# A change to a kernel

A Trainium2 kernel in raw Bass. Each change is traced through the code before it is run; then its result is given, and at the end why.

## The inputs

From the reference program:

~~~python
D_MODEL = 1024
BATCH = 1
SEQ = 512
DEPTH = 1
N_META = 16
ATT_HEADS = 4
ATT_HEAD_DIM = 64
ATT_V_DIM = 2 * ATT_HEAD_DIM
REC_HEADS = 4
REC_DK = 128
REC_DV = 128
ATT_WIDTH = ATT_HEADS * ATT_V_DIM
REC_WIDTH = REC_HEADS * REC_DV
MIX_WIDTH = ATT_WIDTH + REC_WIDTH
COL_SIZES = (
    ATT_HEADS * 2 * ATT_HEAD_DIM,
    ATT_HEADS * 2 * ATT_HEAD_DIM,
    ATT_WIDTH,
    REC_HEADS * REC_DK,
    REC_HEADS * REC_DK,
    REC_WIDTH,
    REC_WIDTH,
)
IN_COLS = sum(COL_SIZES)
SPLIT_POINTS = tuple(int(v) for v in np.cumsum(COL_SIZES)[:-1])
Q_BLOCK = 128
REC_CHUNK = 64
ROPE_THETA = 10000.0
PEER_HEADS = 8
PEER_QUERY_DIM = 256
N_KEYS = 128
N_EXPERTS = N_KEYS * N_KEYS
PEER_TOPK = 16
PEER_BLOCK = 128
EPS = 1e-6
DEPTH_2 = 4
N_MIXERS = 3
EXPAND = 2
D_INNER = EXPAND * D_MODEL
POOL_WINDOWS = (2, 4, 8, 16)
N_POOL_GROUPS = len(POOL_WINDOWS)
POOL_GROUP = D_INNER // N_POOL_GROUPS
CONV_WIDTH = 3
N_HEADS = 16
QK_NOPE_DIM = 128
QK_ROPE_DIM = 64
Q_LORA_RANK = 384
def setup_inputs(seed=0):
    out = dict(first_inputs(seed))
    for name, value in second_inputs(seed + 1).items():
        if name != "x":
            out[name + "_2"] = value
    return out
def setup_inputs(seed=0):
    import zlib
    import numpy as np
    out = dict(_drawn_inputs(seed))
    spreads = {}
    factors = {'diff_lambda_k2': 4.173,
     'pool_norm_2': 2.777,
     'pool_scale_2': 3.941,
     'conv_norm_2': 2.79,
     'mla_norm_2': 8.0,
     'mla_q_norm_2': 8.0,
     'mla_kv_norm_2': 8.0,
     'final_norm_2': 2.795}
    for name, (base, spread) in spreads.items():
        noise = np.random.default_rng([zlib.crc32(name.encode()), seed]).standard_normal(out[name].shape)
        drawn = base * np.exp(spread * noise) if base else spread * noise
        out[name] = __import__('jax').numpy.asarray(drawn.astype(out[name].dtype))
    for name, factor in factors.items():
        out[name] = (out[name] * factor).astype(out[name].dtype)
    return out
~~~

## The kernel

This version passes the check below. Parts that the changes do not touch are left out, as marked.

~~~python
import math
from contextlib import ExitStack
import numpy as np
import concourse.bass as bass
from concourse import mybir
F32 = mybir.dt.float32
F32R = mybir.dt.float32r
BF16 = mybir.dt.bfloat16
PARTS = 3
BATCH = 8
I32 = mybir.dt.int32
U32 = mybir.dt.uint32
# ... lines 13 to 15 left out
P = 128
D = 1024
KD = D // P
T = 512
TT = T // P
M = 16
TM = T + M
# ... lines 23 to 25 left out
HEADS = 4
# ... lines 27 to 36 left out
QL, KL = 3, 2
# ... lines 38 to 56 left out
SLAB_AT, N_FIRST = _starts(_FIRST, 0)
# ... lines 58 to 77 left out
TILE_AT, N_TILES = _starts(
    (("ak", 4), ("aq", 4), ("rf", 4), ("av", 5), ("rq", 4), ("ri", 5), ("rg", 4), ("wo", 8), ("wq", 16), ("sk", 16),
     ("hid", KEYS), ("pin0", 32), ("pgrp0", 16), ("pout0", 8), ("cin", 64), ("cout", 8),
     ("mlat", 6), ("mz", 16), ("mqr", 8), ("mhead", 48), ("mout", 8),
     ("pin1", 32), ("pgrp1", 16), ("pout1", 8)), 0)
# ... lines 83 to 85 left out
    tiles = [("q", 0), ("k", 0), ("q", 1), ("k", 1)] + [("v", t) for t in range(TT)]
# ... lines 87 to 99 left out
def _weight_places(tile):
# ... lines 101 to 103 left out
    first = (QL + KL) * i + (QL if x == "k" else 0)
# ... lines 105 to 168 left out
NORM_I = {name: i for i, (name, _) in enumerate(NORMS)}
NORM_K = dict(NORMS)
NORM_AT, _ = _starts(NORMS, 0)
# ... lines 172 to 182 left out
CONST_AT, N_CONST = _starts(
    (("ident", P), ("rot", P), ("causal", P), ("iota", P), ("invfreq", 1), ("sign", 1)), 0)
# ... lines 185 to 192 left out
        self.eng, self.sem, self.n, self.i, self.per = eng, sem, 0, None, 0
# ... lines 194 to 200 left out
        self.i, self.per, self.start = i, per, self.n
# ... lines 202 to 205 left out
def build(nc, a):
    with ExitStack() as ctx:
        psA = ctx.enter_context(nc.psum_tensor("ring_banks", [P, 4, 512], F32))
        psB = ctx.enter_context(nc.psum_tensor("work_banks", [P, 4, 512], F32))
        psBf = psB[:, :, :].rearrange("p b n -> p (b n)")
# ... lines 211 to 225 left out
        def sem(name):
            return ctx.enter_context(nc.semaphore(name))
# ... lines 228 to 236 left out
        ident16 = halved("ident16", "mask16", P)
        causal16 = halved("causal16", "mask16", P, at=P)
# ... lines 239 to 248 left out
        ident = const[:, 0:P]
# ... lines 250 to 267 left out
        ri = region("ri", TT + 1, T)
# ... lines 269 to 271 left out
        mixed = raw[:, 0:KD * T].rearrange("p (k t) -> p k t", k=KD)
        mixed_lo = rounded("mixed_lo", "raw", KD, T)
        pairT = mixed[:, HEADS:2 * HEADS, :]
# ... lines 275 to 282 left out
        kT = region("kT", HEADS, TM)
        qT = region("qT", HEADS, T)
# ... lines 285 to 287 left out
        av = region("av", TT + 1, T)
        probs = region("probs", 2, TM)
        lgm = over("levels", place["ropt"], GLA_LEVELS + 1, P)
        wgt = region("wgt", TM)
        wT = region("wT", TT + 1, P)
# ... lines 293 to 299 left out
        assert top[0] <= place["av"]
# ... lines 301 to 385 left out
        def raw_parts(name, *columns):
            parts = [nc.alloc_sbuf_tensor_at(f"raw_{name}{i}", [P, n, T], F32R, offset=base + 4 * column)[:]
                     for i, (column, n) in enumerate(columns)]
            def raw(k):
                out = []
                for half in range(2):
                    x, n = half * KD + k, 0
                    for part, (_, size) in zip(parts, columns):
# ... lines 394 to 398 left out
        mix_raw = (place["kT"] + 63) // 64 * 64
# ... lines 400 to 421 left out
        s_ones = sem("ones_set")
        whr = sem("slab_hi_ready")
        split = sem("slab_split")
        split_v_ = sem("slab_split_by_vector")
        xsc = sem("normed_scaled")
        xhi = sem("normed_hi_ready")
# ... lines 428 to 433 stand in the diff
        z_h = sem("gated_split")
        p_vh = sem("v_hi_ready")
        p_vs = sem("v_split")
        loaded = [sem(f"slab{r}_loaded") for r in range(RING)]
        done = sem("tile_computed")
# ... lines 439 to 462 left out
        a_t = sem("att_weights_transposed")
        a_c = sem("att_weights_copied")
        a_o = sem("att_out")
        a_oc = sem("att_out_copied")
# ... lines 467 to 526 left out
        s_out = sem("output_written")
        block = ctx.enter_context(nc.Block())
        def slab(s):
            return whi[s % RING], wlo[s % RING]
        def normed(name, k):
            if name in STREAMED and name != "fin2":
# ... lines 533 to 539 stand in the diff
            return s + 1 - 2 * (s > SLAB_AT["sk"])
        def slab_in(eng, s, i=None, per=RING):
            eng.wait_ge(split_v_ if s in VECTOR_SLABS else split, at(LOW_N[s], i, per))
        @block.sync
        def _(sp):
            def load_slab(src, s, j, i=None):
                if s >= RING:
                    step = 0 if i is None else FREED[s] - FREED[s - RING]
                    sp.wait_ge(done, at(FREED[s - RING], i, step))
                piece = src[j] if i is None else src[bass.ds(i * RING + j, 1)].rearrange("o p n -> p (o n)")
                sp.dma_start(slot[s % RING], piece.rearrange("p (k m) -> p k m", k=8)).then_inc(loaded[s % RING], 16)
            def layer(name, n, first=True):
# ... lines 552 to 554 left out
                for s in range(s0, s0 + min(n, RING) if first else s0):
# ... lines 556 to 558 left out
                if name == "mout":
                    for x in range(RING, n):
                        last, k = OUT_ORDER[8 * (x - RING) + 7]
                        if k == 15:
                            sp.wait_ge(done, TILE_AT["mout"] + last + 1)
# ... lines 564 to 585 left out
            for name, n in _FIRST[1:]:
                layer(name, n)
                if name == "aq":
                    sp.wait_ge(done, TILE_AT["ak"] + 4)
# ... lines 590 to 599 left out
            def next_u(u, i=None):
                s = U_AT + RING + u
                if u < KEYS - RING:
                    sp.wait_ge(done, at(FREED[s - RING], i, 4))
# ... lines 604 to 658 left out
            for name, n in _SECOND:
                layer(name, n, first=name != "pin0")
                if name == "mlat":
                    sp.wait_ge(done, TILE_AT["cout"] + 8)
# ... lines 663 to 668 left out
        def _(pool):
# ... lines 670 to 675 left out
            def split_slabs(s0, n):
                with pool.Fori(0, n // RING) as i:
                    for r in range(RING):
                        split_slab(s0 + r, i)
                for s in range(s0 + n // RING * RING, s0 + n):
                    split_slab(s)
            def split_v(b, gi):
                for r in range(4):
# ... lines 684 to 690 stand in the diff
            pool.wait_ge(g_x, 1)
            pool.tensor_tensor(kd, kd, kk, ALU.mult).then_inc(g_q, 1)
            pool.wait_ge(g_x, 3)
            pool.tensor_tensor(qd, qd, q_rec, ALU.mult).then_inc(g_q, 1)
            split_slabs(SLAB_AT["wo"], SLAB_AT["sk"] - SLAB_AT["wo"])
            split_slabs(U_AT, AHEAD * TT)
# ... lines 697 to 702 left out
            split_slabs(SLAB_AT["mlat"], SLAB_AT["pin1"] - SLAB_AT["mlat"])
# ... lines 704 to 706 left out
        def _(pe):
            def norm(name, meta=False):
                n, k0, kn = NORM_I[name], NORM_AT[name], NORM_K[name]
                if n:
                    pe.wait_ge(msr, NORM_I["fin1"] if name == "pool0" else n)
                if name in STREAMED:
                    pe.wait_ge(squ, k0 + kn)
# ... lines 714 to 717 left out
                for k in range(kn):
                    pe.wait_ge(sqr, k0 + k + 1)
                    if meta:
                        pe.matmul(psB[:, 2, 0:M], ones, sq[:, (k0 + k) % 2, T:TM], start=(k == 0), stop=(k == kn - 1))
                    pe.matmul(psB[:, 3, :], ones, sq[:, (k0 + k) % 2, 0:T],
                              start=(k == 0), stop=(k == kn - 1)).then_inc(squ, 1)
            def spread_tokens(name):
                pe.wait_ge(n_f, STREAMED.index(name) + 1)
                for x in range(2 if name == "pool0" else 1):
                    for c in range(TT):
                        factor = token_rstd[:, x, c:c + 1].to_broadcast([P, P])
                        mm = pe.matmul(psB[:, 2 - x, c * P:(c + 1) * P], factor, ident, start=True, stop=True)
                mm.then_inc(n_sp, 1)
            def sum_heads(first, bank):
                for h in range(HEADS):
                    pe.wait_ge(h_sq, first + h + 1)
# ... lines 734 to 737 left out
            def spread_factor(h, bank):
                for c in range(TT):
                    factor = head_factor[:, h, c:c + 1].to_broadcast([P, P])
                    mm = pe.matmul(psB[:, bank, c * P:(c + 1) * P], factor, ident, start=True, stop=True)
                mm.then_inc(h_sp, 1)
            def free_bank(t, i=None, per=0):
                if t >= RING:
                    pe.wait_ge(out_, at(t - RING + 1, i, per))
                return psA[:, t % RING, :]
# ... lines 747 to 756 left out
            def first_tiles(name):
                s0, t0 = SLAB_AT[FIRST_OF[name]], TILE_AT[FIRST_OF[name]]
                for r in range(RAW_TILES[name]):
# ... lines 760 to 763 left out
                    for k in range(8):
# ... lines 765 to 771 left out
                        if k == 7:
                            mm.then_inc(done, 1)
# ... lines 774 to 777 left out
            def in_halves(bank, r, w, first, second, size, k):
                for part, x in ((1, 0), (0, 1), (0, 0)):
                    start, stop = k == 0 and part == 1, k == 7 and part + x == 0
                    pe.matmul(psA[:, bank, 0:TH], w[part], first[x], start=start, stop=stop)
                    mm = pe.matmul(psB[:, r, 0:size], w[part], second[x], start=start, stop=stop)
                return mm
            def first_tiles_of_all():
                s0 = SLAB_AT["ak"]
# ... lines 786 to 788 left out
                for k in range(8):
# ... lines 790 to 795 left out
                    if k == 7:
                        mm.then_inc(done, 1)
# ... lines 798 to 802 left out
                for r in range(1, 4):
# ... lines 804 to 808 left out
                    mm.then_inc(done, 1)
            def project8(name, n, x=(xh, xlo), between=None, fresh=None, done_tiles=0):
                s0, t0 = SLAB_AT[name], TILE_AT[name]
                def tiles(r0, count, i, first=0):
                    for r in range(r0, r0 + count):
                        slab_in(pe, s0 + first + r, i)
                        free_bank(t0 + first + r, i, 4)
                    for k in range(8):
                        if fresh and r0 == max(done_tiles - 4, 0) and i is None:
                            pe.wait_ge(fresh[0], fresh[1] + k + 1)
                        for r in range(r0, r0 + count):
                            w = pick(slab(s0 + r), k)
                            mm = product(pe, psA[:, (t0 + r) % RING, :], w, pick(x, k, slice(0, T)), k == 0, k == 7)
                            if k == 7:
                                mm.then_inc(done, 1)
# ... lines 824 to 836 left out
                first = 4 if fresh or between else 0
                if n - first >= 4 and (fresh or n > 4):
                    with pe.Fori(0, (n - first) // 4) as i:
                        for r in range(4):
                            tiles(r, 1, i, first)
            def project_with_meta(name):
# ... lines 843 to 845 left out
                for r in range(4):
# ... lines 847 to 851 left out
                    mm.then_inc(done, 1)
            def project16(name, x, ready, base=0):
                s0, t0 = SLAB_AT[name], TILE_AT[name]
                with pe.Fori(0, 2) as i:
                    for r in range(4):
# ... lines 857 to 864 left out
                        mm.then_inc(done, 1)
            def tokens_first(name, meta_bank, between):
                s0, t0 = SLAB_AT[name], TILE_AT[name]
                for r in range(4):
                    between(r)
                    slab_in(pe, s0 + r)
                    for t in range(TT + 1):
                        if r == 0 and t < TT:
                            free_bank(t0 + t)
                        bank = psA[:, (t0 + t) % RING, :] if t < TT else psB[0:M, meta_bank, :]
# ... lines 875 to 878 left out
                    mm.then_inc(done, 1 if r < 3 else 2)
# ... lines 880 to 898 left out
            tokens_first("av", 3, rotate_some)
# ... lines 900 to 902 left out
            pe.wait_ge(out_, TILE_AT["av"] + TT + 1)
            def filler(name, r, k0, k1):
                s0, t = SLAB_AT[name], TILE_AT[name] + r
                if k0 == 0:
                    pe.wait_ge(out_, t)
                bank = psA[:, 0, :]
                if name == "ri":
                    for k in range(k0, k1):
# ... lines 911 to 917 left out
                else:
                    slab_in(pe, s0 + r)
                    for k in range(k0, k1):
                        mm = product(pe, bank, pick(slab(s0 + r), k), pick((xh, xlo), k, slice(0, T)), k == 0, k == 7)
                if k1 == 8:
                    mm.then_inc(done, 1)
            def scores(n):
                h, i = divmod(n, TT)
# ... lines 926 to 944 stand in the diff
                pe.wait_ge(a_w, n + 1)
                if n:
# ... lines 947 to 953 stand in the diff
                if i == 0 and h:
                    pe.wait_ge(a_oc, h)
# ... lines 956 to 962 stand in the diff
                for pair in range(2):
                    if lv:
                        pe.wait_ge(g_c, 2 * lv + pair - 1)
                    for h in (2 * pair, 2 * pair + 1):
                        for c in range(TT):
                            keys = lev[lv % 2][:, h, c * P:(c + 1) * P]
                            late = keys.rearrange("p (b t) -> p b t", t=2 * half)[:, :, half:2 * half]
                            x = (h % 2 * TT + c) * P // 2
                            mm = pe.matmul(psA[:, 1 + pair, x:x + P // 2], keys, late, start=True, stop=True)
                    mm.then_inc(g_a, 1)
            def diagonal(heads):
                for h in heads:
                    pe.wait_ge(g_c, 2 * GLA_LEVELS + h - 1)
                    for c in range(TT):
                        mm = pe.matmul(psA[:, 1 + h % 2, c * P:(c + 1) * P], kk[:, h, c * P:(c + 1) * P],
                                       q_rec[:, h, c * P:(c + 1) * P], start=True, stop=True)
                    mm.then_inc(g_a, 1)
            def turn_keys(h):
                if h >= 2:
                    pe.wait_ge(g_k, h - 1)
                for c in range(TT):
                    mm = pe.transpose(psA[:, 1 + h % 2, c * P:(c + 1) * P], kd[:, h, c * P:(c + 1) * P], ident)
                mm.then_inc(g_t, 1)
            scores(0)
            for n in range(HEADS * TT):
# ... lines 988 to 993 stand in the diff
                    diagonal((0, 1))
                turn(n)
                if n + 1 < HEADS * TT:
                    scores(n + 1)
                else:
                    turn_keys(2)
                    turn_keys(3)
# ... lines 1001 to 1007 stand in the diff
                    pe.wait_ge(g_c, G_COPIES)
# ... lines 1009 to 1014 stand in the diff
                for h in range(HEADS):
                    if n == 0:
                        left, right = kdT[0:M, h, TT, :], ri[0:M, TT, h * P:(h + 1) * P]
                    else:
                        left, right = kdT[:, h, n - 1, :], ri[:, n - 1, h * P:(h + 1) * P]
# ... lines 1020 to 1024 left out
            pe.wait_ge(a_oc, HEADS)
            pe.wait_ge(g_s, TT)
            pe.wait_ge(g_q, 2)
            for h in range(HEADS):
                for c in range(TT):
                    o = psA[:, h, c * P:(c + 1) * P]
                    pe.matmul(o, ri[:, c, h * P:(h + 1) * P], pairT[:, h, c * P:(c + 1) * P], start=True, stop=False)
# ... lines 1032 to 1034 left out
            def attention_half(k):
                pe.wait_ge(m_h, k + 1)
                for r in range(4):
                    product(pe, psA[:, (t0 + r) % RING, :], pick(slab(s0 + r), k), pick((xh, mixed_lo), k), k == 0, False)
# ... lines 1039 to 1057 left out
            for r in range(4):
                for k in range(HEADS, 8):
                    pe.wait_ge(m_h, k + 1)
                    mm = product(pe, psA[:, (t0 + r) % RING, :], pick(slab(s0 + r), k), pick((xh, mixed_lo), k), False, k == 7)
                mm.then_inc(done, 1)
            for r in range(4, 8):
# ... lines 1064 to 1067 left out
                mm.then_inc(done, 1)
# ... lines 1069 to 1074 left out
            for tt in range(TT):
                for b in range(4):
# ... lines 1077 to 1081 left out
                    mm.then_inc(done, 1)
            def ahead_tile(u, i=None, per=4):
# ... lines 1084 to 1088 left out
                mm.then_inc(done, 1)
            for tt in range(TT):
# ... lines 1091 to 1099 left out
                pe.transpose(b[:, 0:P], sel[:, 0, :], ident)
                pe.transpose(b[:, P:2 * P], sel[:, 1, :], ident)
                pe.transpose(b[:, 2 * P:3 * P], gates.rearrange("p h k -> p (h k)"), ident).then_inc(p_tp, 1)
# ... lines 1103 to 1122 left out
            def out_bank(d):
                return psA[:, d, :] if d < 4 else psB[:, d - 4, :]
            def spread(g, gi, first=False):
                b = g % 2
                for r in range(4):
                    pe.wait_ge(p_w, at(4 * g + r + 1, gi, 8))
                    pe.wait_ge(p_vs, at(4 * g + r + 1, gi, 8))
                    for d in range(KD):
                        mm = product(pe, out_bank(d), pick((vhi[b], vlo[b]), r, slice(d * P, (d + 1) * P)),
                                     (ghi[:, b, :, r, :], glo[:, b, r, :]), first and r == 0, False)
# ... lines 1133 to 1145 left out
            spread(0, None, first=True)
# ... lines 1147 to 1152 left out
            def pool_layer(j):
# ... lines 1154 to 1158 left out
                with pe.Fori(0, 2) as i:
                    for r in range(4):
                        slab_in(pe, s0 + r, i)
                        for half in range(2):
# ... lines 1163 to 1168 left out
                            mm.then_inc(done, 1)
# ... lines 1170 to 1187 left out
            for t in range(8):
# ... lines 1189 to 1194 left out
                mm.then_inc(done, 1)
                if t:
                    rotate_queries(t - 1)
            def head_tile(j):
                ln, (x, i) = (lat_hi, lat_lo), HEAD_TILES[j]
                bank = psA[:, j % 2, :]
# ... lines 1201 to 1211 left out
                mm.then_inc(done, 1)
            def mla_scores(s):
                p, n = divmod(s, TT)
                keys, here = (n + 1) * P, slice(n * P, (n + 1) * P)
# ... lines 1216 to 1220 left out
                for e in range(2):
                    pe.matmul(psB[:, e, 0:keys], qh[:, (2 * p + e) % 4, here], kh[:, (2 * p + e) % 4, 0:keys], start=True, stop=False)
                for e in range(2):
                    rows = slice(64 * e, 64 * e + 64)
                    pe.matmul(psB[:, e, 0:keys], qrope[rows, p, here], ropek[rows, 0:keys], start=False, stop=False)
                for e in range(2):
                    mm = pe.matmul(psB[:, e, n * P:keys], ident16, causal16, start=False, stop=True)
                mm.then_inc(m_s, 1)
            def mla_turn(s):
# ... lines 1230 to 1235 left out
                for e in range(2):
                    for kb in range(n + 1):
                        mm = pe.transpose(psB[:, 2 + e, kb * P:(kb + 1) * P], mp[s % 2][:, e, kb * P:(kb + 1) * P], ident)
                mm.then_inc(m_t, 1)
            def mla_weigh(s):
# ... lines 1241 to 1246 left out
                for e in range(2):
                    for kb in range(n + 1):
                        mm = pe.matmul(psA[:, 2 + e, n * P:(n + 1) * P], vh[p // 2 % 2][:, kb, (2 * p + e) % 4, :],
# ... lines 1250 to 1252 left out
            def out_product(x):
# ... lines 1254 to 1265 left out
                mm = product(pe, psA[:, (tout + r) % RING, :], pick(slab(mout + x // 8), x % 8), pick((xx, mz_lo), k, slice(0, T)),
                             k == 0, k == 15)
                if k == 15:
                    mm.then_inc(done, 1)
# ... lines 1270 to 1297 left out
        def _(act):
            def slab_high(s, i=None, per=RING):
                act.wait_ge(loaded[s % RING], at(16 * (s // RING + 1), i, 16 * per // RING))
                act.activation(whi[s % RING], slot[s % RING], ACT.Copy).then_inc(whr, 1)
            def lat_squares(name, first):
                act.wait_ge(out_, TILE_AT["mlat"] + first + NORM_K[name])
                for k in range(NORM_K[name]):
                    x = NORM_AT[name] + k
                    act.wait_ge(squ, x - 1)
                    act.activation(sq[:, x % 2, 0:T], lat[:, first + k, :], ACT.Square).then_inc(sqr, 1)
# ... lines 1308 to 1319 left out
            def norm(name, ready=None, during=(), behind=(), takes=None, ahead=()):
                k0, kn = NORM_AT[name], NORM_K[name]
                for k in range(kn):
                    if k0 + k >= 2:
                        act.wait_ge(squ, k0 + k - 1)
# ... lines 1325 to 1328 left out
                    act.activation(sq[:, (k0 + k) % 2, 0:T], hT[:, k, :], ACT.Square).then_inc(sqr, 1)
# ... lines 1330 to 1341 left out
                def high(k):
                    act.wait_ge(xsc, SPLIT_AT[name] + k + 1)
                    act.activation(xh[:, k, :], normed(name, k), ACT.Copy).then_inc(xhi, 1)
# ... lines 1345 to 1367 left out
                if name == "mix":
                    act.wait_ge(xm_s, 1)
                    act.activation(xmh, xm[:, 0:KD, :], ACT.Copy).then_inc(xm_h, 1)
# ... lines 1371 to 1373 left out
            def take_scaled(name, dst, r, func=ACT.Copy):
                act.wait_ge(scl, SCALED_AT[name] + r + 1)
                act.activation(dst, psA[:, (TILE_AT[FIRST_OF[name]] + r) % RING, :], func).then_inc(out_, 1)
            def take(dst, t, i=None, per=0, func=ACT.Copy, rows=P, bank=None):
                act.wait_ge(done, at(t + 1, i, per))
                act.activation(dst, psA[0:rows, t % RING if bank is None else bank, :], func).then_inc(out_, 1)
            def take_key(r):
                act.wait_ge(scl, SCALED_AT["mix"] + r + 1)
                act.activation(kraw[:, r, 0:M], psB[:, r, TH:TH + M], ACT.Copy)
                act.activation(kraw[:, r, M:M + TH], psA[:, r, 0:TH], ACT.Copy)
                act.activation(kraw[:, r, M + TH:TM], psB[:, r, 0:TH], ACT.Copy).then_inc(out_, 1)
# ... lines 1385 to 1391 left out
            for r in range(4):
                take(qraw[:, r, :], TILE_AT["aq"] + r)
                slab_high(SLAB_AT["rf"] + r)
                if r == 1:
                    act.activation(late[:, 0, :, 0:TH], xh[:, :, TH:T].bitcast(F32), ACT.Copy).then_inc(late_h, 1)
                if r == 2:
                    act.activation(late[:, 0, :, TH:TH + M], xmh.bitcast(F32), ACT.Copy).then_inc(late_h, 1)
            for r in range(4):
                act.wait_ge(done, TILE_AT["rf"] + r + 1)
                act.activation(kk[:, r, 0:TH], psA[:, (TILE_AT["rf"] + r) % RING, 0:TH], ACT.Sigmoid)
                act.activation(kk[:, r, TH:TM], psB[:, r, 0:TH + M], ACT.Sigmoid).then_inc(out_, 1)
                slab_high(SLAB_AT["av"] + r)
            act.wait_ge(s_f, 1)
            act.activation(cum, cum, ACT.Ln).then_inc(s_g, 1)
            for r in range(3):
                slab_high(SLAB_AT["rq"] + r)
# ... lines 1408 to 1413 stand in the diff
                i = n % TT
                keys = M + (i + 1) * P
                act.wait_ge(a_m, n + 1)
# ... lines 1417 to 1424 stand in the diff
                t = TILE_AT[name] + r
                if name == "ri":
                    take(ri[:, r, :] if r < TT else ri[0:M, TT, :], t, rows=P if r < TT else M, bank=0)
                else:
                    take((q_rec if name == "rq" else gate)[:, r, :], t, bank=0)
            def take_keys(h):
                act.wait_ge(g_t, h + 1)
                act.activation(kdT[:, h, 0:TT, :], psA[:, 1 + h % 2, :].rearrange("p (a b) -> p a b", b=P), ACT.Copy).then_inc(g_k, 1)
# ... lines 1433 to 1443 stand in the diff
                act.wait_ge(a_t, n + 1)
# ... lines 1445 to 1451 stand in the diff
                    take_keys(2)
# ... lines 1453 to 1461 stand in the diff
                        slab_high(SLAB_AT["ri"] + r)
                    elif (name, r) == ("ri", TT):
                        for x in range(RING):
                            slab_high(SLAB_AT["rg"] + x)
                    elif name == "rg":
                        slab_high(SLAB_AT["wo"] + r)
# ... lines 1468 to 1470 left out
                if n == FIRST_LEVEL + GLA_LEVELS + 1:
                    act.wait_ge(g_kd, 1)
                    act.activation(kd, kd, ACT.Exp).then_inc(g_x, 1)
                if n == FIRST_LEVEL + GLA_LEVELS + 2:
                    act.activation(el[:, :, 0:TT], cum[:, :, P - 1:T:P], ACT.Exp).then_inc(g_x, 1)
                    act.wait_ge(g_c, 2 * GLA_LEVELS)
                    act.activation(qd, cum[:, :, 0:T], ACT.Exp).then_inc(g_x, 1)
# ... lines 1478 to 1480 left out
                    act.wait_ge(a_oc, HEADS - 1)
                    for x in range(HEADS - 1):
                        act.activation(head_sq[x], mixed[:, x, :], ACT.Square).then_inc(h_sq, 1)
                if n == HEADS * TT - 1:
                    act.activation(head_sq[h], psA[:, 3, :], ACT.Square).then_inc(h_sq, 1)
# ... lines 1486 to 1491 left out
            for h in range(HEADS):
                act.wait_ge(g_o, h + 1)
                act.activation(head_sq[h], psA[:, h, :], ACT.Square).then_inc(h_sq, 1)
# ... lines 1495 to 1513 left out
            def gate_exp(tt):
                act.wait_ge(p_ge, tt + 1)
                act.activation(gates, gates, ACT.Exp).then_inc(p_gx, 1)
            def take_slots(tt):
                act.wait_ge(p_tp, tt + 1)
                for x, dst in enumerate((it_, jt_, gt_)):
                    mm = act.activation(dst[:, tt * P:(tt + 1) * P], psB[:, tt % 2, x * P:(x + 1) * P], ACT.Copy)
# ... lines 1521 to 1552 left out
            def stages(t0, i):
                for t in (t0, t0 + 1):
                    if t >= 2:
                        act.wait_ge(p_gw[t % 2], at(16 * PIECES * (t // 2), i, 16 * PIECES))
                    for c in range(STAGE // 4):
                        q = c % 4
                        act.wait_ge(p_om, at(STAGE // 4 * t + c + 1, i, STAGE // 2))
                        act.activation(stage[t % 2].rearrange("p g r t -> p (g r) t")[:, :, 4 * c:4 * c + 4]
                                       .rearrange("p j t -> p t j"),
                                       psB[:, q, :].rearrange("p (t j) -> p t j", j=P), ACT.Copy).then_inc(p_st, 1)
# ... lines 1563 to 1567 left out
            def split_v_hi(g, gi):
                b = g % 2
                act.wait_ge(p_v[b], at(16 * (g // 2 + 1), gi, 16))
                for r in range(4):
                    act.activation(vhi[b][:, r, :], vbuf[b][:, r, :], ACT.Copy).then_inc(p_vh, 1)
# ... lines 1573 to 1587 left out
            def pool_layer(j):
                s0 = SLAB_AT[f"pin{j}"]
                t0 = TILE_AT[f"pin{j}"]
                def first(r):
# ... lines 1592 to 1595 left out
                norm(f"pool{j}", ready=(out_, TILE_AT["mout"]) if j else (p_ya, 0),
                     during=rest_of_out if j else (), behind=(s0 + 2, s0 + 3) if j else (), takes=first)
# ... lines 1598 to 1613 left out
            norm("conv", ready=(out_, TILE_AT["pout0"]), during=pairs(cin - 16), behind=(cin + 2, cin + 3),
                 takes=lambda x: take_scaled("conv", cbuf[:, x, :], x, func=ACT.Silu if x == 3 else ACT.Copy))
            def conv_turn(m, i):
                if m:
                    act.wait_ge(c_y, at(m, i, 1))
                for x in range(4):
                    take(cbuf[:, x, :], TILE_AT["cin"] + 4 * m + x, i, 4, func=ACT.Silu if x == 3 else ACT.Copy)
# ... lines 1621 to 1631 left out
            def lat_highs(name, first):
                for k in range(NORM_K[name]):
                    act.wait_ge(xsc, SPLIT_AT[name] + k + 1)
                    act.activation(lat_hi[:, first + k, :], latn[:, first + k, :], ACT.Copy).then_inc(xhi, 1)
# ... lines 1636 to 1668 left out
            def mla_exp(s):
                keys, x = (s % TT + 1) * P, s % 2
# ... lines 1671 to 1673 left out
                for e in range(2):
                    act.activation(mp[x][:, e, 0:keys], psB[:, e, 0:keys], ACT.Exp, bias=mneg[:, x, e:e + 1],
                                   scale=MLA_SCALE, accum_out=msum[:, x, e:e + 1]).then_inc(m_p, 1)
            def copy_turned(s):
# ... lines 1678 to 1681 left out
                act.activation(mpT[:, :, 0:n + 1, :], psB[:, 2:4, 0:(n + 1) * P].rearrange("p e (a b) -> p e a b", b=P),
                               ACT.Copy).then_inc(m_c, 1)
# ... lines 1684 to 1707 left out
        def _(dve):
# ... lines 1709 to 1730 left out
            def token_factors(name):
                first = int(name == "pool0")
                if first:
# ... lines 1734 to 1738 left out
                dve.tensor_scalar(token_ms[:, first, :], sums_at[:, 0, :], 1.0 / D, EPS, ALU.mult, ALU.add).then_inc(msr, 1)
# ... lines 1740 to 1755 left out
                if name in FIRST_OF:
                    step(dve.tensor_copy(rstd[:, 0:T], psB[:, 2, :]))
                    if first:
                        step(dve.tensor_copy(first_rstd, psB[:, 1, :]))
                    step.wait()
            def scale_first(name, r):
                t = TILE_AT[FIRST_OF[name]] + r
                dve.wait_ge(done, t + 1)
                if name == "mix":
                    dve.tensor_tensor(psA[:, r, 0:TH], psA[:, r, 0:TH], rstd[:, 0:TH], ALU.mult)
                    dve.tensor_tensor(psB[:, r, 0:TH + M], psB[:, r, 0:TH + M], rstd[:, TH:TM], ALU.mult).then_inc(scl, 1)
                    return
                dve.tensor_tensor(psA[:, t % RING, :], psA[:, t % RING, :], rstd[:, 0:T], ALU.mult).then_inc(scl, 1)
            def norm(name, src, dst, g, meta=False, width=D):
                k0, kn = NORM_AT[name], NORM_K[name]
# ... lines 1771 to 1773 left out
                else:
                    dve.wait_ge(squ, k0 + kn)
# ... lines 1776 to 1782 left out
                if NORM_I[name]:
                    dve.wait_ge(xnr, k0)
# ... lines 1785 to 1793 left out
                for k in range(kn):
# ... lines 1795 to 1798 left out
                    if name in STREAMED and wide and k >= banks:
                        dve.wait_ge(xnr, k0 + k - banks + 1)
# ... lines 1801 to 1840 left out
            def add_tiles(name, then, upto=0):
                s0, t0 = SLAB_AT[name], TILE_AT[name]
                for k in range(KD):
                    dve.wait_ge(done, t0 + k + 1)
                    dve.tensor_tensor(hT[:, k, :], hT[:, k, :], psA[:, (t0 + k) % RING, :], ALU.add).then_inc(out_, 1)
# ... lines 1846 to 1872 left out
            step(dve.tensor_copy(ident16, ident))
            step(dve.tensor_copy(causal16, causal))
# ... lines 1875 to 1898 left out
            step(dve.tensor_tensor(kT[:, :, 0:M], kmeta, cmeta, ALU.mult))
            step.wait()
            dve.tensor_tensor(kT[:, :, 0:M], kT[:, :, 0:M], rmeta, ALU.add).then_inc(s_mrope, 1)
            dve.wait_ge(s_mrope, 1)
            for j in range(2 * HEADS):
                dve.wait_ge(s_perm, j + 1)
                if j:
                    dve.wait_ge(s_rope, j)
                raw, dst = (kraw[:, j, M:TM], kT[:, j, M:TM]) if j < HEADS else (qraw[:, j - HEADS, :], qT[:, j - HEADS, :])
                step(dve.tensor_tensor(ropt[:, 0:T], psB[:, j % 2, :], sinA[:, M:TM], ALU.mult))
                step(dve.tensor_tensor(dst, raw, cosA[:, M:TM], ALU.mult))
                step.wait()
                dve.tensor_tensor(dst, dst, ropt[:, 0:T], ALU.add).then_inc(s_rope, 1)
# ... lines 1912 to 1918 stand in the diff
                step(dve.tensor_reduce(smax, pair, AX_X, ALU.max))
                step.wait()
                dve.tensor_scalar(nmax, smax, -0.125, None, ALU.mult).then_inc(a_m, 1)
            def weights(n):
                keys = M + (n % TT + 1) * P
                dve.wait_ge(a_p, n + 1)
# ... lines 1925 to 1930 left out
                step(dve.tensor_scalar(probs[:, 1, 0:keys], probs[:, 1, 0:keys], rsum[:, 1:2], None, ALU.mult))
                step.wait()
                if n:
                    dve.wait_ge(a_t, n)
                dve.scalar_tensor_tensor(wgt[:, 0:keys], probs[:, 0, 0:keys], rsum[:, 0:1], probs[:, 1, 0:keys],
# ... lines 1936 to 1963 left out
            def pairs_of(lv):
                half = P >> (lv + 1)
                late = lgm[:, lv, :].bitcast(U32).rearrange("p (b t) -> p b t", t=2 * half)[:, :, half:2 * half]
                for pair in range(2):
                    dve.wait_ge(g_a, 2 * lv + pair + 1)
                    if lv:
                        dve.wait_ge(g_c, 2 * lv + pair - 1)
                    dst = pairT[:, 2 * pair:2 * pair + 2, :].rearrange("p h (c b t) -> p (h c) b t", c=TT, t=2 * half)
                    dve.copy_predicated(dst[:, :, :, half:2 * half],
                                        late.unsqueeze(1).to_broadcast([P, 2 * TT, P // (2 * half), half]),
                                        psA[:, 1 + pair, :].rearrange("p (x b t) -> p x b t", x=2 * TT, t=half)).then_inc(g_c, 1)
            def diagonal(heads):
                mask = lgm[:, GLA_LEVELS, :].bitcast(U32).unsqueeze(1).to_broadcast([P, TT, P])
                for h in heads:
                    dve.wait_ge(g_a, 2 * GLA_LEVELS + h + 1)
                    dve.wait_ge(g_c, 2 * GLA_LEVELS - 1 + h // 2)
                    dve.copy_predicated(pairT[:, h, :].rearrange("p (c t) -> p c t", t=P), mask,
                                        psA[:, 1 + h % 2, :].rearrange("p (c t) -> p c t", t=P)).then_inc(g_c, 1)
# ... lines 1982 to 2019 left out
            def split_mixed(x):
                step(dve.tensor_copy(xh[:, x, 0:T], mixed[:, x, :]))
                step.wait()
                dve.tensor_tensor(mixed_lo[:, x, :], mixed[:, x, :], xh[:, x, 0:T].bitcast(F32), ALU.subtract).then_inc(m_h, 1)
            factor_of_heads(1, 0)
            dve.wait_ge(g_gs, 1)
            for h in range(HEADS):
                dve.wait_ge(h_sq, HEADS + h + 1)
                dve.scalar_tensor_tensor(mixed[:, HEADS + h, :], psA[:, h, :], pcol("rec", h), gate[:, h, :],
                                         ALU.mult, ALU.mult).then_inc(n_m, 1)
            dve.wait_ge(done, TILE_AT["rg"] + 4)
            for h in range(HEADS):
                dve.wait_ge(h_sp, h + 1)
                m = mixed[:, h, :]
# ... lines 2034 to 2037 left out
            for h in range(HEADS):
                dve.wait_ge(n_m, h + 1)
                dve.wait_ge(h_sp, HEADS + h + 1)
                m = mixed[:, HEADS + h, :]
# ... lines 2042 to 2050 left out
            def best16(rows):
                first, cut, second = [], [], []
                for row, rest, best, where in rows:
                    first.append(step(dve.max(best[:, 0:8], row)))
                for x, (row, rest, best, where) in enumerate(rows):
                    step.wait(first[x])
# ... lines 2057 to 2179 left out
            def pool_layer(j):
# ... lines 2181 to 2226 left out
                with dve.Fori(0, 2) as i:
                    step.enter(i, 8)
                    for r in range(8):
                        dve.wait_ge(done, at(t0 + r + 1, i, 8))
# ... lines 2231 to 2333 left out
            def mla_max(s):
                keys, x = (s % TT + 1) * P, s % 2
# ... lines 2336 to 2339 left out
            def mla_weights(s):
                keys, x = (s % TT + 1) * P, s % 2
# ... lines 2342 to 2347 left out
            def mla_gate(p):
                dve.wait_ge(m_v, TT * (p + 1))
                dve.tensor_tensor(mz[:, 2 * p:2 * p + 2, :], psA[:, 2:4, :], mz[:, 2 * p:2 * p + 2, :], ALU.mult).then_inc(m_z, 1)
# ... lines 2351 to 2415 left out
    w1 = np.concatenate([rows[n] if n in rows else _slabs(_tiles(part[n])) for n in ("ak", "aq", "rf", "av", "rq", "ri", "rg")] +
                        [_slabs(_tiles(x["w_out"][0])), _slabs(_tiles(x["peer_w_query"][0])), sub])
# ... lines 2418 to 2431 left out
    tiles = np.concatenate([v[:, h, 0:P].reshape(-1, P, P) for h in range(MLA_HEADS) for v in (qup, kvup)])
# ... lines 2433 to 2465 left out
~~~

## The check

Each version is built for the chip and then run in the instruction-level simulator with its race detector on. The run must end, and the outputs must be finite and agree with the reference within bounds. A version can fail by a data race, a semaphore race, a deadlock, NaN or inf, wrong values, a read of memory that it has not written, or a refusal by the build. The simulator fills memory that was never written with NaN and refuses most reads of bytes that still belong to an earlier tile.

## Change 1, to the kernel above

~~~diff
--- before.py
+++ after.py
@@ -428,6 +428,7 @@
         xm_s = sem("meta_scaled")
         xm_h = sem("meta_hi_ready")
         xm_l = sem("meta_split")
+        av_z = sem("att_meta_values_zeroed")
         late_h = sem("late_tokens_hi_copied")
         late_l = sem("late_tokens_lo_copied")
         m_h = sem("mixed_split")
@@ -533,7 +534,10 @@
                 return psB[:, (0, 1)[k % 2] if name == "mla" else (0, 1, 3)[k % 3], :]
             return xn[:, k, 0:T]
         def meta_turned(i):
-            return psB[0:M, 3, T - P:T] if i < TT - 1 else psB[0:M, 1, P:2 * P]
+            return psB[:, 3, T - P:T] if i < TT - 1 else psB[:, 1, P:2 * P]
+        def scores_of(i, p):
+            first = p * (2 * T if i < TT - 1 else 2 * T - M)
+            return psBf[:, first:first + M + (i + 1) * P]
         def pick(parts, *index):
             return tuple(p[(slice(None),) + index] for p in parts)
         def slab_n(s):
@@ -684,7 +688,10 @@
                     pool.wait_ge(p_vh, at(4 * b + r + 1, gi, 8))
                     pool.tensor_tensor(vlo[b][:, r, :], vbuf[b][:, r, :], vhi[b][:, r, :].bitcast(F32),
                                        ALU.subtract).then_inc(p_vs, 1)
-            split_slabs(0, SLAB_AT["ri"])
+            split_slabs(0, SLAB_AT["av"])
+            pool.wait_ge(done, TILE_AT["ak"] + 4)
+            pool.memset(av[:, TT, :], 0.0).then_inc(av_z, 1)
+            split_slabs(SLAB_AT["av"], SLAB_AT["ri"] - SLAB_AT["av"])
             pool.wait_ge(s_rope, 2 * HEADS)
             pool.memset(pairT, 0.0).then_inc(g_z, 1)
             split_slabs(SLAB_AT["ri"], 4)
@@ -926,19 +933,18 @@
                 keys = M + (i + 1) * P
                 if n:
                     pe.wait_ge(a_p, n)
-                if i == TT - 1:
-                    pe.wait_ge(a_c, n)
-                cuts = [0, keys] if i < TT - 1 else [0, T, keys]
-                for k0, k1 in zip(cuts, cuts[1:]):
+                cuts = [((0, keys),)] * 2 if i < TT - 1 else [((0, T), (T, keys)), ((0, M), (M, keys))]
+                for x in range(len(cuts[0])):
                     for p in range(2):
+                        k0, k1 = cuts[p][x]
                         q = qT[64 * p:64 * p + 64, h, i * P:(i + 1) * P]
-                        pe.matmul(psBf[:, 2 * T * p + k0:2 * T * p + k1], q, kT[64 * p:64 * p + 64, h, k0:k1],
-                                  start=True, stop=False)
-                for k0, k1 in zip(cuts, cuts[1:]):
-                    c0 = max(k0, keys - P)
-                    for p in range(2):
-                        mm = pe.matmul(psBf[:, 2 * T * p + c0:2 * T * p + k1], ident16, causal16[:, c0 - keys + P:k1 - keys + P],
-                                       start=False, stop=True)
+                        pe.matmul(scores_of(i, p)[:, k0:k1], q, kT[64 * p:64 * p + 64, h, k0:k1], start=True, stop=False)
+                for p in range(2):
+                    for k0, k1 in cuts[p]:
+                        c0 = max(k0, keys - P)
+                        if c0 < k1:
+                            mm = pe.matmul(scores_of(i, p)[:, c0:k1], ident16, causal16[:, c0 - keys + P:k1 - keys + P],
+                                           start=False, stop=True)
                 mm.then_inc(a_s, 1)
             def turn(n):
                 i = n % TT
@@ -947,7 +953,7 @@
                     pe.wait_ge(a_c, n)
                 for kb in range(i + 1):
                     pe.transpose(psB[:, 3, kb * P:(kb + 1) * P], wgt[:, M + kb * P:M + (kb + 1) * P], ident)
-                pe.transpose(meta_turned(i), wgt[:, 0:M], ident).then_inc(a_t, 1)
+                pe.transpose(meta_turned(i), wgt[:, 0:P], ident).then_inc(a_t, 1)
             def weigh(n):
                 h, i = divmod(n, TT)
                 pe.wait_ge(a_c, n + 1)
@@ -956,7 +962,7 @@
                 o = psA[:, 3, i * P:(i + 1) * P]
                 for kb in range(i + 1):
                     pe.matmul(o, av[:, kb, h * P:(h + 1) * P], wT[:, kb, :], start=(kb == 0), stop=False)
-                pe.matmul(o, av[0:M, TT, h * P:(h + 1) * P], wT[0:M, TT, :], start=False, stop=True).then_inc(a_o, 1)
+                pe.matmul(o, av[:, TT, h * P:(h + 1) * P], wT[:, TT, :], start=False, stop=True).then_inc(a_o, 1)
             def level(lv):
                 pe.wait_ge(g_l, lv + 1)
                 half = P >> (lv + 1)
@@ -988,6 +994,8 @@
                 lv = n - FIRST_LEVEL
                 for part in FILL.get(n, ()):
                     filler(*part)
+                if n:
+                    weigh(n - 1)
                 if 0 <= lv < GLA_LEVELS:
                     level(lv)
                 if lv == GLA_LEVELS:
@@ -1001,7 +1009,6 @@
                     for h in range(HEADS):
                         mm = pe.transpose(psB[0:M, 0, h * P:(h + 1) * P], kd[:, h, T:TM], ident)
                     mm.then_inc(g_t, 1)
-                weigh(n)
                 if lv == GLA_LEVELS:
                     diagonal((2, 3))
                 if n == HEADS * TT - 2:
@@ -1009,6 +1016,7 @@
                     pe.wait_ge(g_q, 1)
                     turn_keys(0)
                     turn_keys(1)
+            weigh(HEADS * TT - 1)
             filler("rg", 3, 0, 8)
             pe.wait_ge(g_k, HEADS + 1)
             for n in range(TT):
@@ -1408,6 +1416,7 @@
             act.wait_ge(done, TILE_AT["av"] + TT + 1)
             for t in range(TT):
                 act.activation(av[:, t, :], psA[:, (TILE_AT["av"] + t) % RING, :], ACT.Copy).then_inc(out_, 1)
+            act.wait_ge(av_z, 1)
             act.activation(av[0:M, TT, :], psB[0:M, 3, :], ACT.Copy).then_inc(out_, 1)
             slab_high(SLAB_AT["rq"] + 3)
             def exps(n):
@@ -1417,8 +1426,7 @@
                 if n:
                     act.wait_ge(a_w, n)
                 for p in range(2):
-                    at0 = 2 * T * p
-                    mm = act.activation(probs[:, p, 0:keys], psBf[:, at0:at0 + keys], ACT.Exp,
+                    mm = act.activation(probs[:, p, 0:keys], scores_of(i, p), ACT.Exp,
                                         bias=nmax[:, p:p + 1], scale=0.125, accum_out=ssum[:, p:p + 1])
                 mm.then_inc(a_p, 1)
             def take_filler(name, r):
@@ -1433,11 +1441,16 @@
             def level_exp(lv):
                 act.wait_ge(g_d, lv + 1)
                 act.activation(lev[lv % 2], lev[lv % 2], ACT.Exp).then_inc(g_e, 1)
+            def take_attention(n):
+                act.wait_ge(a_o, n + 1)
+                act.activation(mixed[:, n // TT, :], psA[:, 3, :], ACT.Copy).then_inc(a_oc, 1)
             exps(0)
             for n in range(HEADS * TT):
                 h, i = divmod(n, TT)
                 if n in FILLED:
                     take_filler(*FILLED[n])
+                if n and i == 0:
+                    take_attention(n - 1)
                 lv = n - FIRST_LEVEL + 1
                 if 0 <= lv < GLA_LEVELS:
                     level_exp(lv)
@@ -1445,7 +1458,7 @@
                 if n:
                     act.wait_ge(a_o, n)
                 act.activation(wT[:, 0:i + 1, :], psB[:, 3, 0:(i + 1) * P].rearrange("p (a b) -> p a b", b=P), ACT.Copy)
-                act.activation(wT[0:M, TT, :], meta_turned(i), ACT.Copy).then_inc(a_c, 1)
+                act.activation(wT[:, TT, :], meta_turned(i), ACT.Copy).then_inc(a_c, 1)
                 if n + 1 < HEADS * TT:
                     exps(n + 1)
                 else:
@@ -1453,9 +1466,8 @@
                     take_keys(3)
                     act.wait_ge(g_t, HEADS + 1)
                     act.activation(kdT[0:M, :, TT, :], psB[0:M, 0, :].rearrange("p (h b) -> p h b", b=P), ACT.Copy).then_inc(g_k, 1)
-                if i == TT - 1:
-                    act.wait_ge(a_o, n + 1)
-                    act.activation(mixed[:, h, :], psA[:, 3, :], ACT.Copy).then_inc(a_oc, 1)
+                if n == HEADS * TT - 1:
+                    take_attention(n)
                 if n in FILLED:
                     name, r = FILLED[n]
                     if name == "rq":
@@ -1912,7 +1924,8 @@
             def maxima(n):
                 i = n % TT
                 keys = M + (i + 1) * P
-                pair = psBf.rearrange("p (a n) -> p a n", a=2)[:, :, 0:keys]
+                apart = 2 * T if i < TT - 1 else 2 * T - M
+                pair = psBf[:, 0:2 * apart].rearrange("p (a n) -> p a n", a=2)[:, :, 0:keys]
                 dve.wait_ge(a_s, n + 1)
                 if n and i == 0:
                     dve.wait_ge(a_c, n)
~~~

### Trace

1. The diff, hunk by hunk.
- New semaphore `av_z`.
- `meta_turned` widens from partitions 0:16 to 0:128. New `scores_of(i, p)` puts half 1 at `psBf` column 1024 for i<3 and 1008 for i=3.
- Pool: `split_slabs` is cut at `SLAB_AT["av"]`, with a memset of `av[:, TT, :]` between, after `done >= TILE_AT["ak"] + 4`.
- PE `scores`: the `a_c` wait for i=3 is removed, with per-half cuts and reordered mask matmuls.
- `turn`: transposes `wgt[:, 0:P]`.
- `weigh`: the meta matmul contracts over 128 rows.
- PE loop: `weigh(n - 1)` moves to the head of trip n, with `weigh(15)` after the loop.
- ACT: waits on `av_z`, `exps` reads `scores_of`, `take_attention` moves to the head of the next trip, and the `wT` copy covers 128 rows.
- DVE `maxima`: the half distance becomes `apart`.

2. Layout for i=3, keys = 16+512 = 528. Half 0 holds `psBf[0:528]`, which is bank 0 plus columns 0:16 of bank 1. Half 1 starts at 1008 and holds 1008:1024 (bank 1, columns 496:512) and 1024:1536 (bank 2 whole). Bank 3 is no longer touched by scores. Cuts for p=0 are (0,512),(512,528); for p=1 they are (0,16),(16,528). Each matmul stays inside one bank. `meta_turned(3)` is bank 1, columns 128:256, disjoint from both pieces. DVE's `psBf[:, 0:2016]` split in two gives starts 0 and 1008, equal to `scores_of`. For i<3 the starts are 0 and 1024 with keys 144, 272 and 400, as before. Shapes agree.

3. Do the written-bits survive in the now shared bank 1? The Trainium skill, PSUM page, states that a matmul with the first flag clears the bits of the whole bank over the quadrants it writes, and that a later matmul without the flag adds where the bit is set and overwrites where it is clear. Issue order for i=3, all on 128 output partitions:
- x=0, p=0: bank 0, start.
- x=0, p=1: bank 1, columns 496:512, start; it clears bank 1 and sets those columns.
- x=1, p=0: bank 1, columns 0:16, start; it clears bank 1, sets 0:16, and leaves the data at 496:512 with bits clear.
- x=1, p=1: bank 2, start.

Masks, keys−P = 400. p=0, (0,512): c0=400, adds on bank 0 columns 400:512 with `causal16[:, 0:112]`. p=0, (512,528): c0=512, adds on bank 1 columns 0:16, bits set, with `causal16[:, 112:128]`. p=1, (0,16): c0=400 > 16, skipped. p=1, (16,528): c0=400, flat 1408:1536 in bank 2, bits set, full mask. Nothing accumulates on 496:512, so the cleared bits do no harm to the sums. The sums are right.

4. Row tiles. `q = qT[64 * p:64 * p + 64, ...]` and the matching `kT` slice start at partition 0 for p=0 and 64 for p=1, so the two halves are different row tiles. The Trainium skill, PSUM page, states that different row tiles cannot access one bank at the same time, that software must synchronise them, and that two such writes into one bank and quadrant raise a collision error at four or more fp32 columns. Before the change, p=0 wrote banks 0, 1 and p=1 wrote banks 2, 3. After it, at i=3, the matmul x=0, p=1 (rows 64:128, bank 1, 16 columns, partitions 0:128) is followed directly by x=1, p=0 (rows 0:64, bank 1, 16 columns, partitions 0:128). Does any line separate them? The loop body is the single `pe.matmul(scores_of(i, p)[:, k0:k1], ...)`, with no increment and no wait. The only increment is `mm.then_inc(a_s, 1)` on the last mask matmul. The Trainium skill, TensorE page, states that matmuls start and end in program order, but that those on distinct row groups run concurrently, a few nanoseconds apart. Program order therefore does not keep them apart. This is a bank conflict at n=3, and again at 7, 11 and 15.

5. The removed `pe.wait_ge(a_c, n)`. At `scores(3)` the guarded reader is ACT's copy of trip 2: `psB[:, 3, 0:384]` and `meta_turned(2)`, both in bank 3, which scores now leave alone. That closes. Bank 1 at i=3: `turn(3)` follows `a_w >= 4`, behind `a_p >= 4`, so the exps are finished. `scores(4)` then writes banks 0 and 2 while ACT reads banks 3 and 1, which are disjoint. `scores(7)` writes bank 1 after `weigh(3)` waited `a_c >= 4`. `maxima` keeps `dve.wait_ge(a_c, n)` at i=0. No overlap remains.

6. Progress under the new order. ACT trip n waits `a_t >= n+1`, then `a_o >= n`. PE gives `a_o` its n-th increment in `weigh(n - 1)`, ahead of `turn(n)`; that needs `a_c >= n`, which ACT gives in trip n−1. Trip 0: no weigh, `turn(0)`, `scores(1)` needs `a_p >= 1` from `exps(0)`. Trip 4: ACT's `take_attention(3)` needs `a_o >= 4` from `weigh(3)` at the head of PE trip 4, giving `a_oc` = 1. `weigh(4)` in PE trip 5 waits `a_oc >= 1`, met. `weigh(3)` precedes `level(lv)`, and ACT's `level_exp` follows `take_attention`, so there is no cycle. At the end `weigh(15)` waits `a_c >= 16`, and `take_attention(15)` brings `a_oc` to 4. At n=14 the wait `a_oc >= 3` was met in trip 12. The `FILL` table and ACT lines 1468 to 1480 are partly left out.

7. Overwrites under the new order. ACT rewrites `wT` in trip n after `a_o >= n`, so `weigh(n - 1)` has read it. `turn(n)` rewrites bank 3 after `a_c >= n`. `psA[:, 3]` is read by `take_attention` after `a_o` and rewritten after `a_oc >= h`. All three are ordered by semaphores.

8. The wider meta product. `wgt[:, 0:128]` lies inside `wgt[:, 0:keys]`, keys ≥ 144, so it is written and finite. For i<3, `meta_turned` sits at columns 384:512, past the last block at 384. Rows 16:128 of `av[:, TT, :]` are zero from the memset, so the extra rows add nothing. ACT writes rows 0:16 after `av_z >= 1`. PE reads `av` after `a_c`, which ACT increments later than that wait. The values hold.

9. The memset. It is an SBUF target on Pool, which is legal. Pool waits `done >= 4` after splitting the slabs below `av`; the `ak` tiles need only earlier slabs, so it proceeds. The line `assert top[0] <= place["av"]` and the sync wait on the same `done` value suggest that the region is freed there; what else occupied those bytes is left out. Whether the slab counts of the two `split_slabs` calls keep `s0 + r` aligned with `RING` depends on `_FIRST`, also left out.

10. Weighing. Written-bits, counts, values and progress all close on printed lines. A fault that remains is step 4: adjacent matmuls from row tiles 64 and 0 write bank 1 of `psB` on the same quadrants with no semaphore between them, in every `scores(n)` with i=3. It is present on every schedule, first at n=3. The memset's region is an unseen, lesser possibility. The forecast is a PSUM bank conflict reported as a data race.

Verdict before the run: it fails with a data race (chance of passing: 30 in 100).

### Result

The version failed with a data race.

~~~text
PsumBankConflict: PSUM bank conflict (core 0): PE WRITE(work_banks) and the earlier PE WRITE(work_banks) both use PSUM bank 5, partitions 0-31, and nothing orders them: the earlier instruction is PE instruction #752 and engine PE is only synchronized with PE instructions through #719. PSUM collision: two Tensor Engine matmuls from different row tiles (stationary operands at SBUF partitions 64 and 0, tiling mode 64x128) write the same PSUM bank quadrant (partitions 0-127 and 0-127) without ordering. The PE array runs different row tiles of one tiling mode concurrently; on trn2 this is NRT error 1004 (PSUM_COLLISION) at 4 or more fp32 columns per matmul and silently wrong sums at 1-2 columns.
Prior Instruction I-2521 :  PE Matmult out=[dt.float32@work_banks_set+1008:[[2048, 128], [1, 16]]] in=[dt.float32@kT_98_set+135168:[[2112, 64], [1, 16]], dt.float32@qT_99_set+131456:[[2048, 64], [1, 128]]] start_tensor_calc=True stop_tensor_calc=False tile_size=(64, 128) tile_position=(64, 0) 
Current Instruction I-2522 :  PE Matmult out=[dt.float32@work_banks_set+512:[[2048, 128], [1, 16]]] in=[dt.float32@kT_98_set+512:[[2112, 64], [1, 16]], dt.float32@qT_99_set+384:[[2048, 64], [1, 128]]] start_tensor_calc=True stop_tensor_calc=False tile_size=(64, 128) tile_position=(0, 0) 
~~~

## Trying a fix

Step 4 found it. Bank 5 is bank 1 of `work_banks`: I-2521 (rows 64, offset 1008) precedes I-2522 (rows 0, offset 512), and PE is synchronized only through #719. A PE wait can separate them; with the mask matmuls left at the end, their order must stay, since the mask adds to columns 0:16.

~~~diff
--- before.py
+++ after.py
@@ -430,4 +430,5 @@
         xm_l = sem("meta_split")
         av_z = sem("att_meta_values_zeroed")
+        a_half = sem("att_second_half_meta_scored")
         late_h = sem("late_tokens_hi_copied")
         late_l = sem("late_tokens_lo_copied")
@@ -939,5 +940,10 @@
                         k0, k1 = cuts[p][x]
                         q = qT[64 * p:64 * p + 64, h, i * P:(i + 1) * P]
-                        pe.matmul(scores_of(i, p)[:, k0:k1], q, kT[64 * p:64 * p + 64, h, k0:k1], start=True, stop=False)
+                        if i == TT - 1 and (x, p) == (1, 0):
+                            pe.wait_ge(a_half, h + 1)
+                        mm = pe.matmul(scores_of(i, p)[:, k0:k1], q, kT[64 * p:64 * p + 64, h, k0:k1],
+                                       start=True, stop=k1 <= keys - P)
+                        if i == TT - 1 and (x, p) == (0, 1):
+                            mm.then_inc(a_half, 1)
                 for p in range(2):
                     for k0, k1 in cuts[p]:
~~~

Each `scores(n)` with `i == TT - 1` raises `a_half` once, on completion of the row-64 write, and the row-0 write waits for `h + 1`, so the pair is ordered and the wait cannot deadlock. The unmasked 16-column product is also marked as a complete group before its bits are cleared. One semaphore is added to an unseen total. The remaining risk is a second fault behind the first, in the memset's region or the moved attention order. Chance of passing: 77 in 100.

The patched version passed the check.

The pass confirms that ordering the two bank 1 writes removes the race; the patched version was not run on a chip. The patch orders exactly the two writes that the message names; the freed bank 3, the dropped `a_c` wait and the later weighing all stay. The flag `stop=k1 <= keys - P` was never tested alone, so it is not shown to be needed.

## Why change 1 failed

The deciding rule is on the PSUM page of the Trainium skill: matmuls from different row tiles must not write one bank and quadrant at once, and software must synchronise them. Before the change the two halves sat in banks 0, 1 and 2, 3, which kept them apart without any wait. At 16 fp32 columns that page gives error 1004 on a chip (not run).

The trace in hindsight. Step 4 decided it. Step 2's "Bank 3 is no longer touched by scores" and step 5's order of `scores(7)` after `weigh(3)` both hold on the printed lines. Steps 6 and 9 rested partly on left-out lines (`FILL`, `_FIRST`, the earlier occupant of `av`), so step 10 was wrong to say that progress closes on printed lines. The patched version differs from the failing one only in `scores` and its semaphore, so its simulator pass settles those doubts about progress, the memset's region and slab alignment for the check. The trace named no second fault, and none showed.

To carry over. When a PSUM layout change brings outputs of matmuls from different row tiles into one bank and quadrant, list each matmul's bank, quadrants and row tile in issue order. Between two writes from different row tiles of one tiling mode to one bank and quadrant, look for a wait on PE or an explicit drain that orders the second after the first has completed.
